# Two-layer block with MLA, gated convolution, sparse attention and HGRN

A Trainium2 kernel in Tile, and a series of changes to it. Each change is traced through the code, then its result is given.

The kernel walks `PLAN`, a list of weight chunks of 128 by 2048, and for each chunk emits the matmuls, their evacuation and a slice of queued side work. Each chunk is loaded on sync into a `raw` tile, copied by ScalarE into an F32R `hi` tile, and its remainder is computed by VectorE into `lo`, so `mm3` forms a product from three F32R matmuls. `pump` issues the next load only while its slot count added to `state["live"]` stays within `RAW`. Projections accumulate in `mm` PSUM banks, while statistics, attention and recurrence steps use `sd` banks and most are released by `_Side` according to their `after` keys and a cost budget. Activations live mostly in 256- or 272-column `fine` tiles, and the tracked tile dependencies put the semaphore waits between engines.

## The inputs

The reference program's inputs, by name, type and shape:

~~~text
x: float32 [1, 256, 2048]
positions: int32 [1, 256]
pre_norm_g: float32 [2048]
w_in: float32 [2048, 15424]
q_a_norm_g: float32 [512]
w_q_b: float32 [512, 3072]
kv_a_norm_g: float32 [512]
w_kv_b: float32 [512, 4096]
conv_w: float32 [3, 2048]
w_o_mla: float32 [2048, 2048]
w_o_conv: float32 [2048, 2048]
w_out: float32 [2048, 2048]
post_norm_g: float32 [2048]
meta_tokens_2: float32 [16, 2048]
hgrn_lb_logits_2: float32 [2, 1024]
norm_g_2: float32 [1, 2048]
w_in_2: float32 [1, 2048, 12368]
q_norm_g_2: float32 [1, 128]
k_norm_g_2: float32 [1, 128]
idx_k_norm_g_2: float32 [1, 64]
hgrn_out_norm_g_2: float32 [1, 128]
w_branch_2: float32 [1, 2, 1024, 2048]
w_out_2: float32 [1, 2048, 2048]
~~~

## The kernel

This version passes the check below. Parts that the changes do not touch are left out, as marked.

~~~python
from contextlib import ExitStack
import numpy as np
import concourse.bass as bass
import concourse.tile as tile
from concourse import mybir
import concourse._compat as _compat
def _warn_once_fixed(msg, *args, **kwargs):
    kwargs.pop("level", None)
    pass
_compat.warn_once_per_call_stack = _warn_once_fixed
_compat.log.warn_once_per_call_stack = _warn_once_fixed
try:
    import concourse.bass as _b
    _b.log.warn_once_per_call_stack = _warn_once_fixed
except Exception:
    pass
F32 = mybir.dt.float32
F32R = mybir.dt.float32r
I32 = mybir.dt.int32
U8 = mybir.dt.uint8
AF = mybir.ActivationFunctionType
OP = mybir.AluOpType
PSUM = bass.MemoryType.PSUM
EPS = 1e-6
T = 256
NM = 16
TK = T + NM
MLA_SCALE = 192.0 ** -0.5
DSA_SCALE = 128.0 ** -0.5
IDX_SCALE = 16.0 ** -0.5 * 64.0 ** -0.5
NEG = -1e30
OUTSIDE = -1e38
TAKEN = -3e38
_ROPE = np.concatenate([np.r_[16 * b:16 * b + 16, 32 + 16 * b:48 + 16 * b] for b in range(2)])
def _plan():
    A = np.arange
    seq = []
    def full(key, w, c0):
        seq.append((key, w, 0, 2048, A(c0, c0 + 128)))
    def quarters(key, w, cols):
        for q in range(4):
            seq.append(((key, q), w, 512 * q, 512, cols))
    quarters("q_a", "w_in", A(512))
    for t in range(4):
        full(("c_kv", t), "w_in", 512 + 128 * t)
    seq.append(("k_rope", "w_in", 0, 2048, np.concatenate([1024 + _ROPE] * 2)))
    def conv(f):
        full(("c_in", f), "w_in", 3136 + 128 * f)
        full(("c_gate", f), "w_in", 7232 + 128 * f)
    def attn(g):
        heads = range(4 * g, 4 * g + 4)
        a = [(("kn", g), "w_kv_b", np.concatenate([A(h * 256, h * 256 + 128) for h in heads])),
             (("qn", g), "w_q_b", np.concatenate([A(h * 192, h * 192 + 128) for h in heads]))]
        if g % 2 == 0:
            a.append((("qr", g // 2), "w_q_b",
                      np.concatenate([h * 192 + 128 + _ROPE for h in range(4 * g, 4 * g + 8)])))
        a.append((("v", g), "w_kv_b", np.concatenate([A(h * 256 + 128, h * 256 + 256) for h in heads])))
        return [(k, w, 0, 512, c) for k, w, c in a]
    for f in range(4):
        conv(f)
    f = 4
    for g in range(4):
        for j, b in enumerate(attn(g)):
            seq.append(b)
            if j % 2 == 1 and f < 16:
                conv(f)
                f += 1
        if f < 16:
            conv(f)
            f += 1
    while f < 16:
        conv(f)
        f += 1
    for f in range(16):
        full(("b_gate", f), "w_in", 5184 + 128 * f)
        full(("z_conv", f), "w_in", 9280 + 128 * f)
    for f in range(16):
        full(("g_conv", f), "w_in", 13376 + 128 * f)
        full(("o_conv", f), "w_o_conv", 128 * f)
    for h in range(16):
        full(("z_mla", h), "w_in", 1088 + 128 * h)
    for f in range(16):
        full(("g_mla", f), "w_in", 11328 + 128 * f)
        full(("o_mla", f), "w_o_mla", 128 * f)
    for f in range(16):
        full(("out1", f), "w_out", 128 * f)
    kiw = np.concatenate([A(4096, 4176), A(4096, 4144)])
    quarters("kiq", "w_in_2", np.concatenate([kiw, A(3072, 3072 + 384)]))
    for t in range(3, 8):
        full(("q_i", t), "w_in_2", 3072 + 128 * t)
    for h in range(4):
        full(("k_a", h), "w_in_2", 1024 + 128 * h)
    for h in range(8):
        full(("q2", h), "w_in_2", 128 * h)
    for h in range(4):
        full(("v_a", h), "w_in_2", 1536 + 128 * h)
    def head(h):
        full(("f_b", h), "w_in_2", 5200 + 128 * h)
        full(("q_b", h), "w_in_2", 4176 + 128 * h)
        full(("i_b", h), "w_in_2", 6224 + 128 * h)
        full(("z_b", h), "w_in_2", 7248 + 128 * h)
    for h in range(6):
        head(h)
    for h in range(8):
        full(("z_a", h), "w_in_2", 2048 + 128 * h)
    def branch(n, j):
        seq.append((("branch", n, j), "w_branch_2", 1024 * n, 1024, A(256 * j, 256 * j + 256)))
    def gate(n, f):
        full(("gate", n, f), "w_in_2", 8272 + 2048 * n + 128 * f)
    for j in range(8):
        gate(0, 2 * j)
        gate(0, 2 * j + 1)
        branch(0, j)
        if j < 2:
            head(6 + j)
    for f in range(16):
        gate(1, f)
    for j in range(8):
        branch(1, j)
    for f in range(16):
        full(("out2", f), "w_out_2", 128 * f)
    return seq
PLAN = _plan()
NCH = len(PLAN)
_VEC = {}
_n = 0
for _k, _w in (("pre_g", 16), ("post_g", 16), ("g2", 16), ("cw0", 16), ("cw1", 16), ("cw2", 16), ("qa_g", 4),
               ("kva_g", 4), ("lb0", 8), ("lb1", 8), ("qn_g", 1), ("kn_g", 1), ("hg", 1), ("ik_g", 1), ("qn_gs", 1), ("kn_gs", 1), ("ik_gs", 1)):
    _VEC[_k] = slice(_n, _n + _w)
    _n += _w
NVEC = _n
_CST = {}
_n = 0
for _k, _w in (("ident", 128), ("ones", 128), ("mask", 384), ("inv", 1), ("sign", 1)):
    _CST[_k] = slice(_n, _n + _w)
    _n += _w
NCST = _n
def _constants():
# ... lines 139 to 144 left out
    c[:, _CST["inv"]] = np.tile(np.concatenate([inv, inv])[_ROPE], 2)[:, None]
    c[:, _CST["sign"]] = np.tile(np.where(_ROPE < 32, -1.0, 1.0), 2)[:, None]
    tabs = np.zeros((4, 128, TK), np.float32)
    pos = np.arange(TK).astype(np.float32)
    for i, (rd, size) in enumerate(((32, 128), (16, 64))):
        inv = (500000.0 ** (-np.arange(0, rd, 2) / rd)).astype(np.float32)
        ang = inv[:, None] * pos[None]
        cs = np.ones((size, TK), np.float32)
        sn = np.zeros((size, TK), np.float32)
        cs[:rd] = np.tile(np.cos(ang), (2, 1))
        sn[:rd] = np.concatenate([-np.sin(ang), np.sin(ang)])
        tabs[2 * i] = np.tile(cs, (128 // size, 1))
        tabs[2 * i + 1] = np.tile(sn, (128 // size, 1))
    lev = np.zeros((128, 7, 128), np.int32)
    s = np.arange(128)
    for j in range(7):
        B = 1 << j
        t = np.array([b * 2 * B + B + o for b in range(64 // B) for o in range(B)])
        m = (s[:, None] // (2 * B) == t[None] // (2 * B)) & (s[:, None] % (2 * B) < B)
        lev[:, j] = np.tile(m, (1, 2))
    return c, tabs, lev.reshape(128, 7 * 128)
def _swap(half):
    return [(i + half) % (2 * half) if i < 2 * half else i for i in range(32)]
COST = {"c_in": 0.4, "c_gate": 1.8, "kn": 1.4, "qn": 1.4, "qr": 7.0, "v": 0.0, "b_gate": 0.8, "z_conv": 1.6, "k_a": 1.8,
        "q_i": 1.6, "q2": 1.8, "v_a": 0.4, "i_b": 0.4, "f_b": 0.7, "q_b": 0.8, "z_b": 0.8, "z_a": 1.6, "gate": 0.4,
        "branch": 1.4, "out1": 0.0}
class _Side:
    def __init__(self):
        self.q = []
        self.done = {}
        self.credit = 0.0
        self.now = 0
    def add(self, cost, fn, *args, after=()):
        self.q.append((cost, fn, args, after))
    def mark(self, key):
        self.done[key] = self.now
    def pop(self, late=True):
        for n, (cost, fn, args, after) in enumerate(self.q[:8]):
            if all(k[1:] in self.done if k[0] == "~" else k in self.done and (late or self.done[k] < self.now)
                   for k in after):
                self.q.pop(n)
                self.credit -= cost
                fn(*args)
                self.mark((fn.__name__,) + args[:2])
                return True
        return False
    def run(self, budget):
        self.credit = min(self.credit + budget, budget)
        while self.credit > 0 and self.q and self.pop(False):
            pass
    def need(self, key):
        while key not in self.done:
            assert self.q and self.pop(), key
def body(ctx, tc, a):
    nc = tc.nc
    PE, V, A, G = nc.tensor, nc.vector, nc.scalar, nc.gpsimd
    const = ctx.enter_context(tc.tile_pool(name="const", bufs=1))
    wpool = ctx.enter_context(tc.tile_pool(name="weights", bufs=1))
    dpool = ctx.enter_context(tc.tile_pool(name="dram", bufs=1, space=bass.MemoryType.DRAM))
    fpool = ctx.enter_context(tc.tile_pool(name="fine", bufs=1))
    ppool = ctx.enter_context(tc.tile_pool(name="psum", bufs=1, space=PSUM))
    ctx.enter_context(tc.manual_schedule())
    NFINE = 100
    def fine(cols=T, dt=F32, rows=128):
        return fpool.tile([rows, cols], dt, name="f", tag="f", bufs=NFINE)
    def wide(cols):
        return fpool.tile([128, cols], F32, name="w", tag="w", bufs=5)
    def col(n, rows=128):
        return fpool.tile([rows, n], F32, name="c", tag="c", bufs=8)
    def acc_bank():
        return ppool.tile([128, 512], F32, name="mm", tag="mm", bufs=4)
    def side_bank():
        return ppool.tile([128, 512], F32, name="sd", tag="sd", bufs=4)
    vec = const.tile([128, NVEC], F32, name="vec")
    A.dma_start(vec, a["vec"])
    cst = const.tile([128, NCST], F32, name="cst")
    eps = const.tile([128, 1], F32, name="eps")
    V.memset(eps, EPS)
    def vc(key, j=0, rows=128):
        return vec[:rows, _VEC[key].start + j:_VEC[key].start + j + 1]
    ident = cst[:, _CST["ident"]]
    ones = cst[:, _CST["ones"]]
    raw, hi, lo = {}, {}, {}
    RAW = 4
    state = {"live": 0}
    loads = []
    def raw_tile(dt=F32):
        return wpool.tile([128, 2048], dt, name="raw", tag="raw", bufs=RAW)
    def w_dma(i):
        raw[i] = raw_tile()
        nc.sync.dma_start(raw[i], a["wts"][i])
    def pump():
        while loads and state["live"] + loads[0][0] <= RAW:
            n, fn, args = loads.pop(0)
            state["live"] += n
            fn(*args)
    def w_hi(i):
        if i < NCH:
            hi[i] = wpool.tile([128, 2048], F32R, name="hi", tag="hi", bufs=4)
            A.activation(hi[i], raw[i], AF.Copy)
    def lo_part(i, p, n):
        if p == 0:
            lo[i] = wpool.tile([128, 2048], F32R, name="lo", tag="lo", bufs=3)
        s = slice(p * 2048 // n, (p + 1) * 2048 // n)
        V.tensor_sub(lo[i][:, s], raw[i][:, s], hi[i][:, s].bitcast(F32))
        if p == n - 1:
            del raw[i]
            state["live"] -= 1
            pump()
    def w_lo(i):
        if i < NCH:
            lo_part(i, 0, 1)
    class Split:
        def __init__(self, cols=T):
            self.h, self.l = fine(cols, F32R), fine(cols, F32R)
        def put(self, src, sl=slice(None), scale=None):
            if scale is None:
                A.activation(self.h[:, sl], src, AF.Copy)
                V.tensor_sub(self.l[:, sl], src, self.h[:, sl].bitcast(F32))
            else:
                A.activation(self.h[:, sl], src, AF.Copy, scale=scale)
                V.scalar_tensor_tensor(self.l[:, sl], src, scale, self.h[:, sl].bitcast(F32),
                                       op0=OP.mult, op1=OP.subtract)
            return self
    def mm3(ps, i, ws, x, xs, first, last):
        wh, wl = hi[i][:, ws], lo[i][:, ws]
        PE.matmul(ps, wh, x.h[:, xs], start=first, stop=False)
        PE.matmul(ps, wh, x.l[:, xs], start=False, stop=False)
        PE.matmul(ps, wl, x.h[:, xs], start=False, stop=last)
    def mm_full(i, xs_list, sl=slice(0, T), half=None):
        ps = acc_bank()[:, :sl.stop - sl.start]
        nk = len(xs_list)
        for k in range(nk):
            if k == nk // 2 and half is not None:
                half()
            mm3(ps, i, slice(128 * k, 128 * k + 128), xs_list[k], sl, k == 0, k == nk - 1)
        return ps
    def mm_cols(i, xs_list, o, ncol):
        ps = acc_bank()[:, :T]
        nk = len(xs_list)
        for k in range(nk):
            mm3(ps, i, slice(ncol * k + 128 * o, ncol * k + 128 * o + 128), xs_list[k], slice(0, T),
                k == 0, k == nk - 1)
        return ps
    def rsqrt(out, v, y, u):
        A.activation(y, v, AF.Sqrt)
        V.reciprocal(y, y)
        V.tensor_mul(u, v, y)
        V.tensor_mul(u, u, y)
        V.tensor_scalar(u, u, -0.5, 1.5, op0=OP.mult, op1=OP.add)
        V.tensor_mul(out, y, u)
    side = _Side()
    H1, XR = [], []
    xin = {}
    rr = {}
    def x_dma(k):
        xin[k] = fine()
        nc.sync.dma_start(xin[k], a["xT"][:, 256 * k:256 * k + 256])
    def x_split(k):
        H1.append(Split().put(xin[k], scale=vc("pre_g", k)))
    def x_square(k):
        A.activation(xin[k], xin[k], AF.Square)
    def x_sum(k0):
        for k in range(k0, k0 + 4):
            if k:
                V.tensor_add(xin[0], xin[0], xin[k])
    def w_dma_part(i, p, n):
        if p == 0:
            raw[i] = raw_tile()
        s = slice(p * 2048 // n, (p + 1) * 2048 // n)
        nc.sync.dma_start(raw[i][:, s], a["wts"][i, :, s])
    for k in range(4):
        loads += [(0, x_dma, (k,)), (1 if k == 0 else 0, w_dma_part, (0, k, 4))]
    for p in range(2):
        loads += [(0, x_dma, (4 + 2 * p,)), (0, x_dma, (5 + 2 * p,)), (1 - p, w_dma_part, (1, p, 2))]
    for q in (2, 3):
        loads += [(0, x_dma, (4 * q + j,)) for j in range(4)] + [(1, w_dma, (q,))]
    loads += [(1, w_dma, (i,)) for i in range(4, NCH)]
    pump()
    pos_i = fine(T, I32)
    G.dma_start(cst, a["cst"])
    G.dma_start(pos_i, a["pos"].to_broadcast([128, T]))
    hi[0] = wpool.tile([128, 2048], F32R, name="hi", tag="hi", bufs=4)
    for k in range(4):
        x_split(k)
        s = slice(512 * k, 512 * k + 512)
        A.activation(hi[0][:, s], raw[0][:, s], AF.Copy)
        lo_part(0, k, 4)
    for k in range(4, 8):
        x_split(k)
    w_hi(1)
    w_lo(1)
    w_hi(2)
    def row_stats():
        ps = side_bank()[:, :T]
        PE.matmul(ps, ones, xin[0], start=True, stop=True)
        xin.clear()
        v = fine()
        V.tensor_scalar(v, ps, 1.0 / 2048, EPS, op0=OP.mult, op1=OP.add)
        rr["r1"], rr["r1sq"] = fine(), fine()
        rsqrt(rr["r1"], v, fine(), fine())
        A.activation(rr["r1sq"], rr["r1"], AF.Square)
    def rope_tables():
        inv = cst[:, _CST["inv"]]
        ang = fine()
        V.tensor_copy(ang, pos_i)
        V.tensor_scalar(ang, ang, inv, None, op0=OP.mult)
        n = fine()
# ... lines 353 to 364 left out
        A.activation(rr["sin"], ang, AF.Sin)
        V.tensor_scalar(rr["sin"], rr["sin"], cst[:, _CST["sign"]], None, op0=OP.mult)
        ab = fine()
        A.activation(ab, ang, AF.Abs)
        V.tensor_scalar(ab, ab, -1.0, float(np.pi / 2), op0=OP.mult, op1=OP.add)
        A.activation(rr["cos"], ab, AF.Sin)
    QA, KV = [], []
    stat = {}
    def lora_evac(ps, gain, t, out, key):
        s = Split().put(ps, scale=vc(gain, t))
        out.append(s)
        sq = fine()
        A.activation(sq, ps, AF.Square)
        if t == 0:
            stat[key] = sq
        else:
            V.tensor_add(stat[key], stat[key], sq)
    def lora_sum(key):
        ps = side_bank()[:, :T]
        PE.matmul(ps, ones, stat[key], start=True, stop=True)
        stat[key] = ps
        t = fine()
        V.scalar_tensor_tensor(t, stat[key], 1.0 / 512, rr["r1sq"], op0=OP.mult, op1=OP.mult)
        V.tensor_scalar(t, t, EPS, None, op0=OP.add)
        rsqrt(t, t, fine(), fine())
        rr[key] = fine()
        V.tensor_mul(rr[key], t, rr["r1"])
        del stat[key]
    def q_tables():
        rr["cq"], rr["sq"] = fine(), fine()
        V.tensor_mul(rr["cq"], rr["cos"], rr["qa"])
        V.tensor_mul(rr["sq"], rr["sin"], rr["qa"])
    def kv_col():
        ps = side_bank()[:, :2]
        for t in range(2):
            PE.matmul(ps[:, t:t + 1], rr["kv"][:, 128 * t:128 * t + 128], ident[:, 0:1], start=True, stop=True)
        rr["kvc"] = col(2)
        V.tensor_copy(rr["kvc"], ps)
    kr = {}
    def rotate(ps, half, c, s, out, n=T, g=None, gs=None, rows=slice(0, 128)):
        t = fine(n)
        V.stream_shuffle(t[rows], ps, _swap(half))
# ... lines 407 to 413 left out
    def krope_evac(ps):
        kr["k"] = fine()
        rotate(ps, 16, rr["cos"], rr["sin"], kr["k"])
    def krope_scale():
        V.tensor_mul(kr["k"], kr["k"], rr["r1"])
    KN, QN, QR, VV, PT, ATT = {}, {}, {}, {}, {}, {}
    SM = {}
# ... lines 421 to 441 left out
    def attn_s2(h):
        ps = side_bank()[:, :384]
        for j in range(3):
            PE.transpose(ps[:, 128 * j:128 * j + 128], SM[h][:, 128 * j:128 * j + 128], ident)
        PT[h] = wide(384)
        A.activation(PT[h], ps, AF.Copy)
        del SM[h]
# ... lines 449 to 466 left out
    U = {}
    tmp = {}
    def c_in(f, ps):
        t = fine()
        A.activation(t, ps, AF.Copy)
        V.tensor_mul(t, t, rr["r1sq"])
        tmp["ci"] = t
    def c_gate(f, ps):
        u = fine(T + 2)
        V.memset(u[:, 0:2], 0.0)
        V.tensor_mul(u[:, 2:], ps, tmp.pop("ci"))
        U[f] = fine()
        V.tensor_scalar(U[f], u[:, 2:], vc("cw2", f), None, op0=OP.mult)
        V.scalar_tensor_tensor(U[f], u[:, 1:T + 1], vc("cw1", f), U[f], op0=OP.mult, op1=OP.add)
        V.scalar_tensor_tensor(U[f], u[:, 0:T], vc("cw0", f), U[f], op0=OP.mult, op1=OP.add)
    def silu(ps, r, n=T):
        z, s = fine(n), fine(n)
        V.tensor_mul(z, ps, r)
        A.activation(s, z, AF.Sigmoid)
        V.tensor_mul(z, z, s)
        return z
    def gate(ps, r):
        z = fine()
        V.tensor_mul(z, ps, r)
        A.activation(z, z, AF.Sigmoid)
        return z
    YC, YA, ACC, MG, OG, XT = [], [], {}, [], [], []
    def b_gate(f, ps):
        V.tensor_mul(U[f], ps, U[f])
        V.tensor_mul(U[f], U[f], rr["r1"])
    def z_conv(f, ps):
        z = silu(ps, rr["r1"])
        V.tensor_mul(z, z, U.pop(f))
        YC.append(Split().put(z))
    def g_conv(f, ps):
        tmp["g"] = gate(ps, rr["r1"])
    def o_conv(f, ps):
        ACC[f] = fine()
        V.tensor_mul(ACC[f], ps, tmp.pop("g"))
    def z_mla(h, ps):
        z = silu(ps, rr["r1"])
        V.tensor_mul(z, z, ATT.pop(h))
        YA.append(Split().put(z))
    def o_mla(f, ps):
        g = tmp.pop("g")
        V.tensor_mul(g, ps, g)
        V.tensor_add(g, g, ACC.pop(f))
        MG.append(Split().put(g))
    def out1(f, ps, s):
        sq = fine()
        A.activation(sq, ps, AF.Square)
        og = fine()
        if f < 15:
            A.activation(og, ps, AF.Copy, scale=vc("post_g", f))
        else:
            V.tensor_scalar(og, ps, vc("post_g", f), None, op0=OP.mult)
        OG.append(og)
        if f == 0:
            tmp["ss"] = sq
        elif f < 15:
            V.tensor_add(tmp["ss"], tmp["ss"], sq)
        else:
            PE.matmul(s, ones, sq, start=False, stop=True)
            rr["v"], rr["s"] = fine(), fine()
            A.activation(rr["s"], s, AF.Sqrt, scale=1.0 / 2048, bias=eps)
            V.tensor_scalar(rr["v"], s, EPS / 2048, EPS * EPS, op0=OP.mult, op1=OP.add)
    def out1_sum():
        s = side_bank()[:, :T]
        PE.matmul(s, ones, tmp.pop("ss"), start=True, stop=False)
        return s
    def x_reload(f):
        t = fine()
        A.dma_start(t, a["xT"][:, 256 * f:256 * f + 256])
        XT.append(t)
    H2 = []
    XS = slice(NM, TK)
    meta = {}
    tabs = []
    def meta_load():
        meta["T"] = fine()
        A.dma_start(meta["T"], a["metaT"])
    def tab_load():
        for i in range(4):
            t = fine(TK)
            A.dma_start(t, a["tabs"][i])
            tabs.append(t)
    def meta_stats():
        sq, v = fine(), col(NM)
        A.activation(sq, meta["T"], AF.Square)
        V.tensor_reduce(v, sq.rearrange("p (k t) -> p t k", t=NM), axis=mybir.AxisListType.X, op=OP.add)
        meta["v"] = v
    def meta_scale():
        ps = side_bank()[:, :NM]
        PE.matmul(ps, ones, meta["v"], start=True, stop=True)
        v = col(NM)
        V.tensor_scalar(v, ps, 1.0 / 2048, EPS, op0=OP.mult, op1=OP.add)
        rr["R2"] = fine(TK)
        rsqrt(rr["R2"][:, :NM], v, col(NM), col(NM))
    def h2_meta(k):
        s = Split(TK)
        s.put(meta["T"][:, NM * k:NM * k + NM], slice(0, NM), scale=vc("g2", k))
        H2.append(s)
    def h2_scaled(q):
        for k in range(4 * q, 4 * q + 4):
            G.tensor_tensor(XT[k], XT[k], rr["s"], op=OP.mult)
    def h2_put(ks, scale=False):
        def low(k):
            V.scalar_tensor_tensor(H2[k].l[:, XS], OG[k], vc("g2", k), H2[k].h[:, XS].bitcast(F32),
                                   op0=OP.mult, op1=OP.subtract)
# ... lines 576 to 585 left out
    def h2_square(q):
        for k in range(4 * q, 4 * q + 4):
            A.activation(XT[k], OG[k], AF.Square)
            if k:
                G.tensor_tensor(XT[0], XT[0], XT[k], op=OP.add)
    def r2_scale():
# ... lines 592 to 601 left out
        rr["R2x"] = R2[:, NM:]
    def r2_col():
        ps = side_bank()[:, :2]
        for t in range(2):
            PE.matmul(ps[:, t:t + 1], rr["R2x"][:, 128 * t:128 * t + 128], ident[:, 0:1], start=True, stop=True)
        rr["R2c"], rr["R2c2"] = col(2), col(2)
        V.tensor_copy(rr["R2c"], ps)
        V.tensor_mul(rr["R2c2"], rr["R2c"], rr["R2c"])
    x1_dram = dpool.tile([128, 16 * T], F32, name="x1")
    def x1_inv():
        t = rr.pop("s")
        V.reciprocal(t, t)
        rr["sinv"] = t
    def x1_make(k0):
        for k in range(k0, k0 + 4):
            G.tensor_tensor(OG[k], OG[k], rr["sinv"], op=OP.mult)
            nc.sync.dma_start(x1_dram[:, 256 * k:256 * k + 256], OG[k])
            OG[k] = None
    def x1_load(f):
        OG[f] = fine()
        A.dma_start(OG[f], x1_dram[:, 256 * f:256 * f + 256])
    ki, QI, WI = {}, {}, {}
    def kiw_evac(ps):
        ki["k"], ki["w"], ki["sq"] = fine(TK), fine(T), fine(TK)
        A.activation(ki["sq"][:64], ps[:64], AF.Square)
        A.activation(ki["w"][64:80], ps[64:80, NM:], AF.Copy)
        rotate(ps[:64], 8, tabs[2][:64], tabs[3][:64], ki["k"][:64], TK, vc("ik_g", 0, 64), vc("ik_gs", 0, 64),
               slice(0, 64))
    def ki_scale():
        ps = side_bank()[:, :TK]
        PE.matmul(ps, ones[:64], ki["sq"][:64], start=True, stop=True)
# ... lines 633 to 639 left out
        A.activation(k[64:], k[:64], AF.Copy)
    def wi_make():
        ps = side_bank()[:, :32]
        for t in range(2):
            PE.transpose(ps[:, 16 * t:16 * t + 16], ki["w"][64:80, 128 * t:128 * t + 128], ident[64:80, 64:80])
        w = col(32)
        for t in range(2):
            V.tensor_scalar(w[:, 16 * t:16 * t + 16], ps[:, 16 * t:16 * t + 16], rr["R2c2"][:, t:t + 1], IDX_SCALE,
                            op0=OP.mult, op1=OP.mult)
        WI["w"] = w
    def qi_evac(t, ps):
        QI[t] = fine()
        rotate(ps, 8, tabs[2][:, NM:], tabs[3][:, NM:], QI[t])
    NK0 = NM + 128
    BOTH = ((0, slice(0, NK0), NK0), (1, slice(NK0, NK0 + TK), TK))
    sel = {}
    def idx_head(h):
        ps = side_bank()[:, :NK0 + TK]
        half = slice(64 * (h % 2), 64 * (h % 2) + 64)
# ... lines 659 to 671 left out
        if h % 2:
            del QI[h // 2]
    def sel_bound():
        s = sel["s"]
        V.memset(s[:64, 80:NK0], OUTSIDE)
        V.memset(s[:64, NK0 + 208:], OUTSIDE)
    def sel_round(r):
        s = sel["s"]
        for t, sl, n in BOTH:
            m8 = col(8)
            V.max(m8, s[:, sl])
            V.match_replace(s[:, sl], m8, s[:, sl], TAKEN)
    def sel_pen():
        s = sel["s"]
        V.tensor_scalar(s, s, -2e38, NEG, op0=OP.is_gt, op1=OP.mult)
    KA, Q2, V2, VM2, OA, fq = {}, {}, {}, {}, {}, {}
    def ka_evac(h, ps):
        KA[h], stat["k", h] = fine(TK), fine(TK)
        A.activation(stat["k", h], ps, AF.Square)
        rotate(ps, 16, tabs[0], tabs[1], KA[h], TK, vc("kn_g"), vc("kn_gs"))
    def ka_scale(h):
        sq = stat.pop(("k", h))
        ps = side_bank()[:, :TK]
        PE.matmul(ps, ones, sq, start=True, stop=True)
        V.scalar_tensor_tensor(sq, ps, 1.0 / 128, rr["R2sq"], op0=OP.mult, op1=OP.mult)
        V.tensor_scalar(sq, sq, EPS, None, op0=OP.add)
        rsqrt(sq, sq, fine(TK), fine(TK))
        V.tensor_mul(sq, sq, rr["R2"])
        V.tensor_mul(KA[h], KA[h], sq)
    def q2_evac(h, ps):
        Q2[h], fq[h] = fine(), fine()
        A.activation(fq[h], ps, AF.Square)
        rotate(ps, 16, tabs[0][:, NM:], tabs[1][:, NM:], Q2[h], T, vc("qn_g"), vc("qn_gs"))
    def q2_stat(h):
        ps = side_bank()[:, :2]
        for t in range(2):
            PE.matmul(ps[:, t:t + 1], fq[h][:, 128 * t:128 * t + 128], ones[:, 0:1], start=True, stop=True)
        if h == 0:
            fq["c"] = col(16)
        V.tensor_mul(fq["c"][:, 2 * h:2 * h + 2], ps, rr["R2c2"])
        del fq[h]
    def q2_scale():
        c = fq["c"]
        V.tensor_scalar(c, c, 1.0 / 128, EPS, op0=OP.mult, op1=OP.add)
        rsqrt(c, c, col(16), col(16))
        for t in range(2):
            V.tensor_scalar(c[:, t:16:2], c[:, t:16:2], rr["R2c"][:, t:t + 1], DSA_SCALE, op0=OP.mult, op1=OP.mult)
        fq["n"] = col(16)
        V.tensor_scalar(fq["n"], c, -1.0, None, op0=OP.mult)
    def va_evac(g, ps):
        V2[g] = fine(TK)
        V.tensor_mul(V2[g], ps, rr["R2"])
    def to_rows(src, store, mstore, key, mcol):
# ... lines 725 to 732 left out
        A.activation(mstore[mk][:, mcol:mcol + 128], ps[:NM, 256:384], AF.Copy)
    def va_rows(g):
        to_rows(V2[g], V2, VM2, g, 128 * (g % 2))
    PA, PTA = {}, {}
    def dsa_1(h):
        ps = side_bank()[:, :NK0 + TK]
        for t, sl, n in BOTH:
# ... lines 740 to 780 left out
    FB, QB, VB, VBM, KS, TP, AT, AX, AM, OB, ZB = ({} for _ in range(11))
# ... lines 782 to 795 left out
    def fb_evac(h, ps):
        z = fine(TK)
        V.tensor_mul(z, ps, rr["R2"])
        A.activation(z, z, AF.Sigmoid)
        V.tensor_scalar(z, z, lb["o"][:, h:h + 1], lb["l"][:, h:h + 1], op0=OP.mult, op1=OP.add)
        FB[h] = z
    def qb_evac(h, ps):
        QB[h] = silu(ps, rr["R2x"])
    def ib_evac(h, ps):
        VB[h] = fine(TK)
        V.tensor_mul(VB[h], ps, rr["R2"])
    def ib_rows(h):
        to_rows(VB[h], VB, VBM, h, 128 * (h % 2))
    def hg_init(p):
        hs = (2 * p, 2 * p + 1)
        for h in hs:
# ... lines 812 to 827 left out
            for j, t in enumerate((FB[h][:, :NM], TP[h][:, 256:264], TP[h][:, 264:268], TP[h][:, 268:270])):
                B = 1 << j
# ... lines 830 to 832 left out
    def totals(h, j):
        if j == 0:
            return FB[h][:, NM:]
        o = 256 - (512 >> j)
        return TP[h][:, o:o + (256 >> j)]
# ... lines 838 to 850 left out
    lev = const.tile([128, 7, 128], U8, name="lev")
    def lev_load():
        for j in range(7):
            t = fine(128, I32)
            A.dma_start(t, a["lev"][:, 128 * j:128 * j + 128])
            V.tensor_copy(lev[:, j], t)
    def hg_level(p, j):
        hs = (2 * p, 2 * p + 1)
        B = 1 << j
# ... lines 860 to 875 left out
    def hg_cross(p):
        hs = (2 * p, 2 * p + 1)
        ps = side_bank()
        for i, h in enumerate(hs):
            PE.matmul(ps[:, 128 * i:128 * i + 128], KS[h][:, NM:NM + 128], QB[h][:, 128:], start=True, stop=True)
        AX[p] = fine()
        A.activation(AX[p], ps[:, :256], AF.Copy)
        for h in hs:
            V.tensor_scalar(QB[h][:, 128:], QB[h][:, 128:], totals(h, 7)[:, 0:1], None, op0=OP.mult)
    def hg_meta(p):
        hs = (2 * p, 2 * p + 1)
        for h in hs:
            ps = side_bank()[:NM, :T]
            PE.matmul(ps, KS[h][:, :NM], QB[h], start=True, stop=True)
            AM[h] = fine(T, F32, NM)
            A.activation(AM[h], ps, AF.Copy)
            del KS[h], QB[h], FB[h], TP[h]
# ... lines 893 to 908 left out
    def ob_stat(h):
        ps = side_bank()[:, :T]
        PE.matmul(ps, ones, stat["o", h], start=True, stop=True)
        V.tensor_scalar(stat["o", h], ps, 1.0 / 128, EPS, op0=OP.mult, op1=OP.add)
    Y2A, Y2B, YB = {}, {}, {}
    def ob_norm(h):
        t = stat.pop(("o", h))
        A.activation(t, t, AF.Sqrt)
        V.reciprocal(t, t)
        V.scalar_tensor_tensor(t, OB.pop(h), vc("hg"), t, op0=OP.mult, op1=OP.mult)
        V.tensor_mul(t, t, ZB.pop(h))
        YB[h] = t
    def y_split(h):
        if h not in Y2B:
            side.need(("ob_norm", h))
            Y2B[h] = Split().put(YB.pop(h))
    def zb_evac(h, ps):
        ZB[h] = silu(ps, rr["R2x"])
    def za_evac(h, ps):
        z = silu(ps, rr["R2x"])
        side.need(("dsa_3", h))
        V.tensor_mul(z, z, OA.pop(h))
        Y2A[h] = Split().put(z)
    G2 = {}
    def gate2(n, f, ps):
        G2[n, f] = gate(ps, rr["R2x"])
    def branch(n, f, ps):
        g = G2.pop((n, f))
        V.tensor_mul(g, ps, g)
        if n == 0:
            ACC[f] = g
        else:
            V.tensor_add(g, g, ACC.pop(f))
            MG.append(Split().put(g))
    def out2(f, ps):
        y = OG[f]
        V.tensor_add(y, ps, y)
        eng = nc.sync if f % 2 else nc.scalar
        eng.dma_start(a["out"][:, 256 * f:256 * f + 256], y)
    def plan_second():
        add = side.add
        add(2.8, r2_scale, after=[("kiq", 3)])
        add(5.5, ki_scale, after=[("r2_scale",)])
        add(0.3, r2_col, after=[("r2_scale",)])
        add(0.3, wi_make, after=[("r2_col",)])
        add(1.7, x1_inv, after=[("r2_scale",)])
        for k in range(0, 16, 4):
            add(0.1, x1_make, k, after=[("~", "x1_inv")])
        for h in range(4):
            add(5.5, ka_scale, h, after=[("r2_scale",), ("k_a", h)])
        for h in range(16):
            add(0.6, idx_head, h, after=[("ki_scale",), ("wi_make",), ("q_i", 7)] + ([("~", "idx_head", h - 1)] if h else []))
        add(0.2, sel_bound, after=[("~", "idx_head", 15)])
        for h in range(8):
            add(1.2, sel_round, h, after=[("~", "sel_bound",)] + ([("~", "sel_round", h - 1)] if h else []))
            add(0.2, q2_stat, h, after=[("q2", h), ("r2_col",)] + ([("~", "q2_stat", 0)] if h else []))
        add(0.8, q2_scale, after=[("~", "q2_stat", h) for h in range(8)])
        add(0.4, sel_pen, after=[("~", "sel_round", 7)])
        for g in range(4):
            add(0.4, va_rows, g, after=[("v_a", g)] + ([("~", "va_rows", g - 1)] if g % 2 else []))
        for n in range(11):
            if 0 <= n - 3 < 8:
                add(0.2, dsa_3, n - 3, after=[("dsa_2", n - 3), ("va_rows", (n - 3) // 2)])
            if 0 <= n - 1 < 8:
                add(0.4, dsa_2, n - 1, after=[("dsa_1", n - 1)])
            if n < 8:
                add(1.3, dsa_1, n, after=[("~", "sel_pen"), ("~", "q2_scale"), ("ka_scale", 3)])
        for p0 in (0, 2):
            for p in (p0, p0 + 1):
                for h in (2 * p, 2 * p + 1):
                    add(0.4, ib_rows, h, after=[("i_b", h)] + ([("~", "ib_rows", h - 1)] if h % 2 else []))
                add(3.0, hg_init, p, after=[("q_b", 2 * p + 1)])
            last = {p: [("hg_init", p)] for p in (p0, p0 + 1)}
            steps = [(1.4, hg_diag, ())] + [(1.5, hg_level, (j,)) for j in range(7)]
            steps += [(0.4, hg_cross, ()), (0.4, hg_meta, ())]
            for c, fn, args in steps:
                for p in (p0, p0 + 1):
                    add(c, fn, p, *args, after=last[p])
                    last[p] = [(fn.__name__, p) + args]
            for h in range(2 * p0, 2 * p0 + 4):
                add(0.6, hg_out, h, after=[("hg_meta", h // 2), ("ib_rows", 2 * (h // 2) + 1)])
            for h in range(2 * p0, 2 * p0 + 4):
                add(0.3, ob_stat, h, after=[("hg_out", h)])
                add(2.8, ob_norm, h, after=[("ob_stat", h), ("z_b", h)])
    def group(i, q, xs_list, widths, banks):
        def one(o, k):
            sl = slice(0, widths[o]) if widths[o] == TK or xs_list[0].h.shape[1] == T else slice(NM, TK)
            mm3(banks[o], i, slice(512 * k + 128 * o, 512 * k + 128 * o + 128), xs_list[4 * q + k], sl,
                q == 0 and k == 0, q == 3 and k == 3)
        for j in range(16):
            if q < 3:
                one(j % 4, j // 4)
            else:
                one(j // 4, j % 4)
    banks = None
    for i, (key, _, _, _, _) in enumerate(PLAN):
        kind = key if isinstance(key, str) else key[0]
        side.now = i
        if kind == "q_a" and key[1] < 2:
            for k in range(4 * key[1] + 8, 4 * key[1] + 12):
                x_split(k)
        if kind == "kiq":
            q = key[1]
            if q == 0:
                for k in range(12, 16):
                    x_reload(k)
                h2_scaled(1)
                h2_put(range(4), True)
            if q < 3:
                h2_put(range(4 * q + 4, 4 * q + 8))
            if q < 2:
                h2_scaled(q + 2)
        w_hi(i + 3)
        w_lo(i + 2)
        if kind == "q_a":
            if key[1] == 0:
                banks = [acc_bank()[:, :T] for _ in range(4)]
            group(i, key[1], H1, [T] * 4, banks)
            if key[1] == 3:
                for t in range(4):
                    lora_evac(banks[t], "qa_g", t, QA, "qa")
        elif kind == "c_kv":
            lora_evac(mm_full(i, H1), "kva_g", key[1], KV, "kv")
        elif kind == "k_rope":
            krope_evac(mm_full(i, H1))
        elif kind in ("c_in", "c_gate", "b_gate", "z_conv", "g_conv", "z_mla", "g_mla"):
            fn = {"c_in": c_in, "c_gate": c_gate, "b_gate": b_gate, "z_conv": z_conv, "g_conv": g_conv,
                  "z_mla": z_mla, "g_mla": g_conv}[kind]
            fn(key[1], mm_full(i, H1))
        elif kind in ("kn", "qn", "qr"):
            src, r = (KV, "kv") if kind == "kn" else (QA, "qa")
            for o in range(4):
                ps = mm_cols(i, src, o, 512)
                if kind == "qr":
                    e = 4 * key[1] + o
                    QR[e] = fine()
                    rotate(ps, 16, rr["cq"], rr["sq"], QR[e])
                else:
                    dst = fine()
# ... lines 1048 to 1097 left out
        elif kind == "branch":
# ... lines 1099 to 1102 left out
            Y = Y2A if n == 0 else Y2B
            ys = [Y[h] for h in range(8)]
            for u in range(2):
                branch(n, 2 * j + u, mm_cols(i, ys, u, 256))
                if n == 1:
                    x1_load(2 * j + u)
        elif kind == "out2":
            out2(key[1], mm_full(i, MG))
        side.mark(key if isinstance(key, tuple) else (key,))
        del hi[i], lo[i]
        if kind == "q_a":
            for k in range(4 * key[1], 4 * key[1] + 4):
                x_square(k)
            if key[1] == 3:
                side.q[:0] = [(0, x_sum, (4 * j,), [("q_a", 3) if j < 3 else ("c_kv", 0)]) for j in range(4)] + [
                              (0, row_stats, (), [("x_sum", 12)]), (0, rope_tables, (), [("q_a", 3)]),
                              (0, lora_sum, ("qa",), [("row_stats",), ("c_kv", 1)]),
                              (0, q_tables, (), [("lora_sum", "qa"), ("rope_tables",)]),
                              (0, lora_sum, ("kv",), [("k_rope",)]),
                              (0, kv_col, (), [("lora_sum", "kv"), ("c_in", 1)]),
                              (0, krope_scale, (), [("k_rope",), ("row_stats",)])]
        elif kind == "kiq":
            h2_square(key[1])
        elif kind == "out1":
            f = key[1]
            if f == 0:
                meta_load()
            elif f == 1:
                lb_make()
                lev_load()
            elif f == 4:
                meta_stats()
            elif f == 5:
                meta_scale()
            if 5 <= f < 13:
                h2_meta(2 * f - 10)
                h2_meta(2 * f - 9)
        side.run(2.8 - COST.get(kind, 0.5))
_ARRAYS = ("wts", "xT", "metaT", "pos", "vec", "cst", "tabs", "lev")
def _layout(i):
    g = {k: np.asarray(v) for k, v in i.items()}
    ws = {"w_in": g["w_in"], "w_q_b": g["w_q_b"], "w_kv_b": g["w_kv_b"], "w_o_mla": g["w_o_mla"],
          "w_o_conv": g["w_o_conv"], "w_out": g["w_out"], "w_in_2": g["w_in_2"][0],
          "w_branch_2": g["w_branch_2"][0].reshape(2048, 2048), "w_out_2": g["w_out_2"][0]}
    wts = np.empty((NCH, 128, 2048), np.float32)
    for n, (_, w, r0, K, cols) in enumerate(PLAN):
        b = ws[w][r0:r0 + K][:, cols]
        wts[n] = b.reshape(K // 128, 128, len(cols)).transpose(1, 0, 2).reshape(128, 2048)
    def fm(v, n):
        return v.reshape(n, 128).T
    x = g["x"][0]
    meta = g["meta_tokens_2"]
    ik = np.tile(g["idx_k_norm_g_2"][0], 2)
    qg, kg = g["q_norm_g_2"][0], g["k_norm_g_2"][0]
    def swapped(v, half):
        return v.reshape(4, 32)[:, _swap(half)].reshape(128, 1)
    parts = [fm(g["pre_norm_g"], 16), fm(g["post_norm_g"], 16), fm(g["norm_g_2"][0], 16), fm(g["conv_w"][0], 16),
             fm(g["conv_w"][1], 16), fm(g["conv_w"][2], 16), fm(g["q_a_norm_g"], 4), fm(g["kv_a_norm_g"], 4),
             fm(g["hgrn_lb_logits_2"][0], 8), fm(g["hgrn_lb_logits_2"][1], 8), fm(qg, 1), fm(kg, 1),
             fm(g["hgrn_out_norm_g_2"][0], 1), fm(ik, 1), swapped(qg, 16), swapped(kg, 16), swapped(ik, 8)]
    cst, tabs, lev = _constants()
    C = np.ascontiguousarray
    return {"wts": wts,
            "xT": C(x.T.reshape(16, 128, T).transpose(1, 0, 2).reshape(128, 16 * T)),
            "metaT": C(meta.T.reshape(16, 128, NM).transpose(1, 0, 2).reshape(128, 16 * NM)),
            "pos": C(g["positions"].astype(np.int32).reshape(1, T)),
            "vec": C(np.concatenate(parts, axis=1)),
            "cst": cst, "tabs": tabs, "lev": lev}
def kernel(**inputs):
# ... lines 1172 to 1176 left out
    for k in _ARRAYS:
        v = arrays[k]
        feed[f"in_{k}_dram"] = v
        aps[k] = nc.dram_tensor(f"in_{k}_dram", v.shape, mybir.dt.from_np(v.dtype), kind="ExternalInput").ap()
    aps["out"] = nc.dram_tensor("out_0_dram", (128, 16 * T), F32, kind="ExternalOutput").ap()
# ... lines 1182 to 1188 left out
~~~

## The check

Each version is built for the chip and then run in the instruction-level simulator with its race detector on. The run must end, and the outputs must be finite and agree with the reference within bounds. A version can fail by a data race (a PSUM bank conflict among them), a semaphore race, a deadlock, NaN or inf, wrong values, a read of memory that it has not written, or a refusal by the build. The simulator fills memory that was never written with NaN and refuses most reads of bytes that still belong to an earlier tile. Tile gives a tile its slot at its first write; tiles of one tag take their slots in the order in which the code first writes them, while other ready work may be reordered; a deadlock over slots is found when the kernel is built.

## Change 1, to the kernel above

This one passes the check and is taken as given; a later change starts from it.

~~~diff
--- before.py
+++ after.py
@@ -204,7 +204,7 @@
     fpool = ctx.enter_context(tc.tile_pool(name="fine", bufs=1))
     ppool = ctx.enter_context(tc.tile_pool(name="psum", bufs=1, space=PSUM))
     ctx.enter_context(tc.manual_schedule())
-    NFINE = 100
+    NFINE = 104
     def fine(cols=T, dt=F32, rows=128):
         return fpool.tile([rows, cols], dt, name="f", tag="f", bufs=NFINE)
     def wide(cols):
@@ -212,9 +212,9 @@
     def col(n, rows=128):
         return fpool.tile([rows, n], F32, name="c", tag="c", bufs=8)
     def acc_bank():
-        return ppool.tile([128, 512], F32, name="mm", tag="mm", bufs=4)
+        return ppool.tile([128, 512], F32, name="mm", tag="mm", bufs=5)
     def side_bank():
-        return ppool.tile([128, 512], F32, name="sd", tag="sd", bufs=4)
+        return ppool.tile([128, 512], F32, name="sd", tag="sd", bufs=3)
     vec = const.tile([128, NVEC], F32, name="vec")
     A.dma_start(vec, a["vec"])
     cst = const.tile([128, NCST], F32, name="cst")
@@ -225,7 +225,7 @@
     ident = cst[:, _CST["ident"]]
     ones = cst[:, _CST["ones"]]
     raw, hi, lo = {}, {}, {}
-    RAW = 4
+    RAW = 3
     state = {"live": 0}
     loads = []
     def raw_tile(dt=F32):
~~~

## Change 2, to the kernel above

~~~diff
--- before.py
+++ after.py
@@ -305,9 +305,11 @@
     def x_square(k):
         A.activation(xin[k], xin[k], AF.Square)
     def x_sum(k0):
-        for k in range(k0, k0 + 4):
-            if k:
-                V.tensor_add(xin[0], xin[0], xin[k])
+        V.tensor_add(xin[k0], xin[k0], xin[k0 + 1])
+        V.tensor_add(xin[k0 + 2], xin[k0 + 2], xin[k0 + 3])
+        V.tensor_add(xin[k0], xin[k0], xin[k0 + 2])
+        if k0:
+            V.tensor_add(xin[0], xin[0], xin[k0])
     def w_dma_part(i, p, n):
         if p == 0:
             raw[i] = raw_tile()
~~~

The change makes `x_sum` add its four squared tiles as a small tree and then add the group's total into `xin[0]`. Two things are to be checked: whether every `xin` tile enters `xin[0]` exactly once before `row_stats` reads it, and whether each `xin[k]` overwritten as a partial sum already holds its square and has no later reader of its old value.

Each `q_a` quarter ends with `x_square` on four tiles, so all sixteen squares are emitted before the step of quarter 3 puts the `x_sum` entries into `side.q`. Group `k0` adds tile `k0 + 1` into `k0`, `k0 + 3` into `k0 + 2`, and `k0 + 2` into `k0`; groups 4, 8 and 12 then add `xin[k0]` into `xin[0]`. That is 3 + 4 + 4 + 4 = 15 additions, and each tile enters once. Groups 0, 4 and 8 wait for `("q_a", 3)`, group 12 for the later `("c_kv", 0)`, and `pop` takes the first ready entry, so group 12 is emitted last. `row_stats` waits for `("x_sum", 12)`.

The unsquared values are read by `x_split`: tiles 0 to 7 before the loop, 8 to 11 at quarter 0, 12 to 15 at quarter 1. Tile `k` is squared at the end of quarter `k // 4`, behind its split. After the tree only `xin[0]` is read, by the `ones` matmul, and `xin.clear()` follows. `x_reload` fetches x again from `a["xT"]`. The tree allocates no tile, so slot use is unchanged.

Verdict: it passes the check.

Result: the version passed the check.

## Change 3, on top of change 1

~~~diff
--- before.py
+++ after.py
@@ -212,9 +212,9 @@
     def col(n, rows=128):
         return fpool.tile([rows, n], F32, name="c", tag="c", bufs=8)
     def acc_bank():
-        return ppool.tile([128, 512], F32, name="mm", tag="mm", bufs=5)
+        return ppool.tile([128, 512], F32, name="mm", tag="mm", bufs=4)
     def side_bank():
-        return ppool.tile([128, 512], F32, name="sd", tag="sd", bufs=3)
+        return ppool.tile([128, 512], F32, name="sd", tag="sd", bufs=4)
     vec = const.tile([128, NVEC], F32, name="vec")
     A.dma_start(vec, a["vec"])
     cst = const.tile([128, NCST], F32, name="cst")
~~~

The change returns the PSUM split to four `mm` banks and four `sd` banks, keeping `RAW` at 3 and `NFINE` at 104. Two things are to be checked: whether four `acc_bank` slots cover the banks that `group` holds open together, with the next chunk waiting for their evacuation, and whether three `raw` slots keep the weight loads ahead of `w_hi` and `w_lo`.

`group` writes `banks[o]` with `o` from 0 to 3 and keeps those four accumulating from `q == 0 and k == 0` to `q == 3 and k == 3`. For `q_a` they are taken once, at quarter 0, and four `lora_evac` calls read them in the step of quarter 3. `mm_full` and `mm_cols` take one bank per call. The first matmul of `c_kv` 0 therefore needs the slot of `banks[0]`, whose readers were all emitted a step earlier; the wait points backwards and ends. Four `mm` and four `sd` tiles of 2 KiB fill the eight banks, and `sd` gains a slot.

With `RAW = 3` the first `pump` issues chunks 0, 1 and 2 and every `x_dma`, whose count is 0, and stops at chunk 3. `lo_part(0, 3, 4)` lets chunk 3 go, `w_lo(1)` chunk 4, so the loop starts with `raw` 2, 3 and 4. In step `i`, `w_hi(i + 3)` reads a chunk already issued; `w_lo(i + 2)` then emits the last reader of `raw[i + 2]`, and `pump` issues chunk `i + 5`, two steps before its own `w_hi`.

Verdict: it passes the check.

Result: the version passed the check.

## Change 4, on top of change 3

~~~diff
--- before.py
+++ after.py
@@ -58,6 +58,7 @@
         return [(k, w, 0, 512, c) for k, w, c in a]
     for f in range(4):
         conv(f)
+    seq.append(("k_rope", "w_in", 0, 2048, np.concatenate([1024 + _ROPE] * 2)))
     f = 4
     for g in range(4):
         for j, b in enumerate(attn(g)):
~~~

The change appends a `k_rope` chunk to the plan after the first four conv pairs, alongside the entry that already follows `c_kv`. Two things are to be checked: whether the `kr["k"]` that attention reads has been multiplied by `rr["r1"]` in `krope_scale`, and whether `wts`, `NCH` and the `raw`, `hi` and `lo` rotation stay in step with the plan's length.

`krope_evac` binds `kr["k"] = fine()` on every call and writes rotated keys into it without a row factor. `krope_scale`, which multiplies by `rr["r1"]`, is queued once, at the end of `q_a` 3, behind `("k_rope",)` and `("row_stats",)`. `x_sum(12)` runs in the step of `c_kv` 1 and `row_stats` in that of `c_kv` 2. After the first `k_rope` chunk, `pop(False)` wants its key from an earlier step, so `krope_scale` runs at the end of `c_in` 0 and scales the first tile. The added chunk follows `c_gate` 3: `krope_evac` rebinds `kr["k"]` to a new tile, and `side.mark` only rewrites a key. No entry is left to multiply that tile, and the attention chunks come after it.

`NCH` is `len(PLAN)`, `_layout` fills one `wts` entry per plan entry, and `loads`, `hi` and `lo` go by the same index, so the weights stay in step and the build goes through.

`x_split` scales x by `pre_g` alone, so the rope keys lack the normalisation factor of each row. The attention scores, and with them the output, are wrong.

Verdict: it gives wrong values.

Result: the version gave wrong values.

~~~text
output 0 (1, 256, 2048): relative error 9.515e-02 (under 2e-2 is asked for); farthest at (0, 219, 1404): -43.85784912109375 for -0.6702039837837219
~~~
